# A change to a kernel

A Trainium2 kernel in raw Bass. Each change is traced through the code before it is run; then its result is given, and at the end why.

## The inputs

From the reference program:

~~~python
D_MODEL = 1024
BATCH = 1
SEQ = 128
DEPTH = 2
DEC_BATCH = 1
DEC_SEQ = 512
PAST_LEN = 128
GRID_W = 64
GLA_HEADS = 4
GLA_DK = 128
GLA_DV = 256
GLA_LOWRANK = 16
GLA_TAU = 16.0
GLA_CHUNK = 64
FNET_GROUPS = 4
FNET_DG = 128
PEER_HEADS = 8
PEER_NKEYS = 128
PEER_DQ = 256
PEER_TOPK = 16
PEER_EXPERTS = PEER_NKEYS * PEER_NKEYS
PEER_BLOCK = 128
ROPE_THETA = 10000.0
EPS = 1e-6
QK_W = GLA_HEADS * GLA_DK
V_W = GLA_HEADS * GLA_DV
F_W = FNET_GROUPS * FNET_DG
IN_W = 2 * QK_W + 2 * V_W + 2 * GLA_LOWRANK + F_W + 2 * D_MODEL
kernel_name = "hybrid_gla_fnet_peer_diffusion_step"
_drawn_inputs = setup_inputs
def setup_inputs(seed: int = 0) -> dict:
    key = jax.random.key(seed)
    ks = jax.random.split(key, 24)
    f32 = jnp.float32
    nrm = lambda k, shape, s: jax.random.normal(k, shape, f32) * s
    D = D_MODEL
    return {
        "x_prompt": nrm(ks[0], (BATCH, SEQ, D), 1.0),
        "x_sample": nrm(ks[1], (DEC_BATCH, DEC_SEQ, D), 1.0),
        "state_gla": nrm(ks[2], (DEC_BATCH, DEPTH, 2, GLA_HEADS, GLA_DK, GLA_DV), 2.0),
        "c": nrm(ks[3], (DEC_BATCH, D), 1.0),
        "c_ctx": nrm(ks[4], (D,), 1.0),
        "w_mod": nrm(ks[5], (DEPTH, D, 6 * D), 0.5 * D ** -0.5),
        "b_mod": nrm(ks[6], (DEPTH, 6 * D), 0.02),
        "norm1": 1.0 + nrm(ks[7], (DEPTH, D), 0.02),
        "w_in": nrm(ks[8], (DEPTH, D, IN_W), D ** -0.5),
        "w_af": nrm(ks[9], (DEPTH, GLA_LOWRANK, QK_W), GLA_LOWRANK ** -0.5),
        "b_af": nrm(ks[10], (DEPTH, QK_W), 0.1),
        "w_ab": nrm(ks[11], (DEPTH, GLA_LOWRANK, QK_W), GLA_LOWRANK ** -0.5),
        "b_ab": nrm(ks[12], (DEPTH, QK_W), 0.1),
        "gla_norm": 1.0 + nrm(ks[13], (DEPTH, V_W), 0.02),
        "w_gla_out": nrm(ks[14], (DEPTH, V_W, D), V_W ** -0.5),
        "w_four_out": nrm(ks[15], (DEPTH, F_W, D), F_W ** -0.5),
        "w_out": nrm(ks[16], (DEPTH, D, D), D ** -0.5),
        "norm2": 1.0 + nrm(ks[17], (DEPTH, D), 0.02),
        "w_query": nrm(ks[18], (DEPTH, D, PEER_HEADS * PEER_DQ), D ** -0.5),
        "sub_keys": nrm(ks[19], (DEPTH, PEER_HEADS, 2, PEER_NKEYS, PEER_DQ // 2), (PEER_DQ // 2) ** -0.5),
        "expert_u": nrm(ks[20], (DEPTH, PEER_EXPERTS, D), D ** -0.5),
        "expert_v": nrm(ks[21], (DEPTH, PEER_EXPERTS, D), 1.0),
        "final_norm": 1.0 + nrm(ks[22], (D,), 0.02),
    }
def setup_inputs(seed=0):
    import zlib
    import numpy as np
    out = dict(_drawn_inputs(seed))
    spreads = {}
    factors = {'state_gla': 2.973, 'gla_norm': 3.782, 'final_norm': 2.822}
    for name, (base, spread) in spreads.items():
        noise = np.random.default_rng([zlib.crc32(name.encode()), seed]).standard_normal(out[name].shape)
        drawn = base * np.exp(spread * noise) if base else spread * noise
        out[name] = __import__('jax').numpy.asarray(drawn.astype(out[name].dtype))
    for name, factor in factors.items():
        out[name] = (out[name] * factor).astype(out[name].dtype)
    return out
~~~

## The kernel

This version passes the check below. Parts that the changes do not touch are left out, as marked.

~~~python
from contextlib import ExitStack
import concourse.bass as bass
import numpy as np
from concourse import mybir
F32 = mybir.dt.float32
U32 = mybir.dt.uint32
ALU = mybir.AluOpType
ACT = mybir.ActivationFunctionType
AX_X = mybir.AxisListType.X
P = 128
D = 1024
KC = D // P
DEPTH = 2
TP, TS = 128, 512
T = TP + TS
CTX, LAT = 0, 1
N = (TP, TS)
NT = (TP // P, TS // P)
COLS = (slice(0, TP), slice(TP, T))
GRID_W = 64
# ... lines 21 to 28 left out
PH = 8
HH = PH // 2
NKEYS = 128
TOPK = 16
# ... lines 33 to 36 left out
PICKS = PH * TOPK
# ... lines 38 to 42 left out
GS = 4
U_RING, V_RING = (4, 6), (4, 4)
LAG = 2 * GS
# ... lines 46 to 57 left out
SLOTS = 4
WCOLS = 256
SLOT = KC * WCOLS * 4
MODS = 6 * D // WCOLS
MOD_FIRST = 4
MOD_RING = 3
def fill_order():
    order = []
    for l in range(DEPTH):
        for s in (CTX, LAT):
# ... lines 68 to 75 left out
            order += [("z", l, s, z, i) for z in range(KC) for i in range(4)]
            order += [("out", l, s, c) for c in range(KC)]
            order += [("query", l, s, h) for h in range(PH)]
# ... lines 79 to 85 stand in the diff
    for n, what in enumerate(FILLS):
        loads[n % SLOTS] += 1
        values.append(16 * loads[n % SLOTS])
    return values
FILL_VALUE = fill_values()
def constants():
# ... lines 92 to 102 left out
    row, col = tok // GRID_W, tok % GRID_W
# ... lines 104 to 118 left out
    lat = np.stack([np.cos(a5), -np.sin(a5)], 1) / np.sqrt(TS)
    lat = lat.reshape(4, P, 2, TS).transpose(1, 0, 2, 3).reshape(P, -1)
    ctx = np.stack([np.cos(a), -np.sin(a)], 1).reshape(P, -1) / np.sqrt(TP)
# ... lines 122 to 124 left out
def weave(*programs):
    waiting = []
    for n, program in enumerate(programs):
        at = next(program, None)
        if at is not None:
            waiting.append((at, n, program))
    while waiting:
        first = min(waiting, key=lambda w: w[:2])
        waiting.remove(first)
        at = next(first[2], None)
        if at is not None:
            waiting.append((max(at, first[0]), first[1], first[2]))
def clock(start, pace):
    return lambda x: start + pace * x
HEAD_US = 92.0
# ... lines 140 to 146 stand in the diff
    return LAT_AT + LAT_PLACE * p
def query_us(h, j):
    return 17.0 * h if h < LATE_HEADS else LATE_US + LATE_PACE * (2 * (h - LATE_HEADS) + j)
# ... lines 150 to 157 left out
def exp_group(u):
    first, pace = unit_piece(u)
    return -int(-(first + pace * PIECES[UNITS[LAT][u][2]][1] - 6.0) // GS) + 1
# ... lines 161 to 168 stand in the diff
def laid_out(inputs):
    f = {name: np.asarray(a) for name, a in inputs.items()}
    def chunks(w, width):
        l, rows, columns = w.shape
# ... lines 173 to 199 left out
def build(nc, x_prompt, x_sample, vectors, w_mod_first, w_mod_turned, cond_rows, w_qk, w_v, w_r, w_lr, w_u, w_zg, w_zf, w_gla_out, w_four_out, w_out,
# ... lines 201 to 204 left out
    def place(name, shape, dt=F32, at=None):
        n = int(np.prod(shape[1:])) * 4
        off = cursor[0] if at is None else at[0]
        t = nc.alloc_sbuf_tensor_at(name, shape, dt, offset=off)
        nxt = (off + n + 31) & ~31
        if at is None:
            cursor[0] = nxt
        else:
            at[0] = nxt
        return t
    cst = place("cst", [P, C_W])
    xT = place("xT", [P, KC, T])
    hT = place("hT", [P, KC, T])
# ... lines 218 to 229 left out
    wts_ctx = place("wts_ctx", [P, NT[CTX], PICKS])
    idx_ctx = place("idx_ctx", [P, NT[CTX], PICKS], U32)
    slots_at = cursor[0]
    zone = slots_at + SLOTS * SLOT
    end = nc.sbuf_usable_end
    slot, raw8, raw4 = [], [], []
    for i in range(SLOTS):
        at = slots_at + i * SLOT
# ... lines 238 to 240 left out
    def mix_area(s):
# ... lines 242 to 272 left out
        a.mT = place(f"mT_{tag}", [P, KC, n], at=[zone + 16 * n])
        a.end = zone + area_end
        return a
# ... lines 276 to 282 stand in the diff
        a.top = place(f"top_{tag}", [P, HH, 2, TOPK], at=at)
        a.ti = place(f"ti_{tag}", [P, HH, 2, TOPK], U32, at=at)
        a.tif = place(f"tif_{tag}", [P, 2, HH, TOPK], at=at)
        a.cand = place(f"cand_{tag}", [P, HH, NCAND], at=at)
        a.best = place(f"best_{tag}", [P, HH, TOPK], at=at)
        a.sel = place(f"sel_{tag}", [P, HH, TOPK], U32, at=at)
        a.parts_int = place(f"parts_int_{tag}", [P, 4, HH, TOPK], U32, at=at)
        a.parts = place(f"parts_{tag}", [P, 4, HH, TOPK], at=at)
        a.place_no = place(f"place_no_{tag}", [P, HH, TOPK], at=at)
        a.step = place(f"step_{tag}", [P, 2, HH, TOPK], at=at)
        a.rank_ab = place(f"rank_ab_{tag}", [P, 2, HH, TOPK], at=at)
        a.keyf = place(f"keyf_{tag}", [P, 2, HH, TOPK], at=at)
        a.bsum = place(f"bsum_{tag}", [P, HH], at=at)
        q = at if queries_at is None else queries_at
        a.qry = [place(f"qry{i}_{tag}", [P, 2, N[s]], at=q) for i in range(2)]
        a.skT = [place(f"skT{i}_{tag}", [P, 2, P], at=q) for i in range(2)]
        return a
    e = [area[LAT].end]
    choosing = [e[0]]
    peer = [peer_area(CTX, choosing, None)]
    peer[CTX].u = [place(f"ubuf{i}_ctx", [P, D], at=e) for i in range(U_RING[CTX])]
    peer[CTX].v = [place(f"vbuf{i}_ctx", [P, D], at=e) for i in range(V_RING[CTX])]
    acc = place("acc", [P, D], at=e)
    assert e[0] <= end, (e[0], end)
    m_at = [zone + 69632]
    crow = place("crow", [P, 2, D], at=m_at)
    modw = [place("modw0", [P, 2, D], at=m_at)]
    assert m_at[0] == area[LAT].end
    m_at = [choosing[0]]
    products = place("products", [P, D], at=m_at)
    modw.append(place("modw1", [P, 2, D], at=m_at))
# ... lines 314 to 320 stand in the diff
    assert q[0] <= area[CTX].end
    out_nat = [place(f"out_nat{t}", [P, D], at=[area[CTX].end + t * PH * 2 * P * 4]) for t in range(NT[LAT])]
    peer[LAT].wts = place("wts_lat", [P, NT[LAT], PICKS], at=e)
    peer[LAT].idx = place("idx_lat", [P, NT[LAT], PICKS], U32, at=e)
    xnat0 = place("xnat0", [P, KC, P], at=e)
    peer[LAT].u = [place(f"ubuf{i}_lat", [P, D], at=e) for i in range(U_RING[LAT])]
# ... lines 327 to 332 stand in the diff
    cos, sin = cst[:, C_COS:C_COS + TS], cst[:, C_SIN:C_SIN + TS]
    mask = [cst[:, C_MF:C_MF + 128].bitcast(U32), cst[:, C_MB:C_MB + 128].bitcast(U32)]
    reset = cst[:, C_RESET:C_RESET + TS]
    cdsd = cst[:, C_CDSD:C_CDSD + 256]
    with ExitStack() as ctx:
        pair = [ctx.enter_context(nc.psum_tensor(f"pair{i}", [P, D], F32)) for i in range(4)]
        ps = [pair[i // 2][:, (i % 2) * 512:(i % 2 + 1) * 512] for i in range(8)]
# ... lines 340 to 355 left out
        def sem(name):
            return ctx.enter_context(nc.semaphore(name))
# ... lines 358 to 360 left out
        s_skey = [sem(f"subkeys{i}_loaded") for i in range(2)]
        s_gu = [[sem(f"u_rows{i}_of{s}_gathered") for i in range(U_RING[s])] for s in range(2)]
        s_gv = [[sem(f"v_rows{i}_of{s}_gathered") for i in range(V_RING[s])] for s in range(2)]
        s_new, s_y = sem("new_state_stored"), sem("y_stored")
        s_set = sem("constants_set")
# ... lines 366 to 371 stand in the diff
        s_rs = [sem(f"rstd_of{s}") for s in range(2)]
        s_h = [sem(f"h_ready_of{s}") for s in range(2)]
# ... lines 374 to 386 left out
        s_x1 = [sem(f"x_mixed_of{s}") for s in range(2)]
        s_qm, s_qc, s_sm, s_sc = sem("query_mm"), sem("query_copied"), sem("score_mm"), sem("scores_copied")
        s_d, s_e, s_idx = sem("best_minus_max"), sem("best_exp"), sem("experts_chosen")
        s_xn, s_xnc = sem("x_natural"), sem("x_natural_copied")
        s_dot, s_gel, s_coef, s_diag = sem("dots_done"), sem("gelu_done"), sem("coef_ready"), sem("diagonals_ready")
        s_pv = [sem("ctx_v_rows_added"), sem("lat_v_rows_added")]
        s_on2 = sem("expert_out_copied")
        s_ot = [sem(f"expert_out_turned_of{s}") for s in range(2)]
        s_xu = [sem(f"tile_updated_of{s}") for s in range(2)]
# ... lines 396 to 398 left out
        def hold(eng, semaphore, value):
            if value > 0:
                eng.wait_ge(semaphore, value)
                eng.sem_inc(s_passed, 1)
        def need(eng, semaphore, value):
            if value > 0:
                eng.wait_ge(semaphore, value)
# ... lines 406 to 426 left out
        def tile_no(l, s, t):
            return l * NT[s] + t
# ... lines 429 to 450 left out
        def _(sp):
# ... lines 452 to 454 left out
            for f, what in enumerate(FILLS):
# ... lines 456 to 467 left out
                if kind == "qk":
# ... lines 469 to 472 left out
                    if h == 0:
                        sp.dma_start(area[s].wlr[:, :, :], w_lr[l, 0]).then_inc(s_wlr, 16)
# ... lines 475 to 486 left out
                elif kind == "z":
# ... lines 488 to 490 left out
                    if z == 0 and i == 3:
# ... lines 492 to 494 left out
                        sp.dma_start(area[s].table[:, :], fourier[:, TABLE_AT[s]:TABLE_AT[s] + TABLE_W[s]]).then_inc(s_table, 16)
# ... lines 496 to 500 left out
            sp.dma_start(y_prompt, hT[:, :, COLS[CTX]]).then_inc(s_y, 16)
            for k in range(0, KC, 2):
                hold(sp, s_h[LAT], 2 * DEPTH * KC + k + 2)
                sp.dma_start(y_sample[:, k:k + 2, :], hT[:, k:k + 2, COLS[LAT]]).then_inc(s_y, 16)
            hold(sp, s_y, 16 * (1 + KC // 2))
# ... lines 506 to 520 stand in the diff
                for p in range(p_end + lag):
                    if p < p_end:
# ... lines 523 to 528 stand in the diff
                            hold(pool, s_dot, place_of(l, s) + p - ring_u + 1)
                        pool.indirect_dma_start(peer[s].u[n % ring_u][:, :], None, u_rows, bass.IndirectOffsetOnAxis(
                            ap=index[:, p // PICKS, p % PICKS:p % PICKS + 1], axis=0)).then_inc(s_gu[s][n % ring_u], 16)
                    p -= lag
                    if p >= 0:
                        n = ring_no(l, s, p)
                        if p >= ring_v:
                            hold(pool, s_pv[s], n - ring_v + 1)
                        pool.indirect_dma_start(peer[s].v[n % ring_v][:, :], None, v_rows, bass.IndirectOffsetOnAxis(
# ... lines 538 to 548 stand in the diff
        def _(pe):
            def mm(out, lhsT, rhs, first, last):
                return pe.matmul(out, lhsT, rhs, start=first, stop=last)
# ... lines 552 to 562 left out
            def modulation(j):
                if j > 0:
                    turn_row(j - 1)
                pe.wait_ge(*loaded(("mod", j)))
                w = slot[slot_of(("mod", j))]
                for k in range(KC):
                    last = mm(ps[1][0:2, 0:WCOLS], scond[:, k, :], w[:, k, :], k == 0, k == KC - 1)
                last.then_inc(s_mod, 1)
            def mix(l, s, at):
                n, nt, b, a, i0 = N[s], NT[s], bank[s], area[s], 2 * l + s
                hs = [hT[:, k, COLS[s]] for k in range(KC)]
                half = lambda ap, j: ap[:, j * n:(j + 1) * n]
                yield at(-35.0)
                if s == CTX and l > 0:
                    pe.wait_ge(s_xnc, l * (NT[0] + NT[1]))
                need(pe, s_x1[1 - s], (l + s) * KC)
                if s == CTX and l > 0:
                    pe.wait_ge(s_sc, 2 * (2 * l) * PH)
# ... lines 581 to 730 left out
                for chunk in range(KC):
                    yield at(OUT_US + OUT_C_US * chunk)
                    pe.wait_ge(*loaded(("out", l, s, chunk)))
                    if chunk >= nb:
                        pe.wait_ge(s_x1[s], l * KC + chunk - nb + 1)
# ... lines 736 to 744 left out
                pe.wait_ge(s_x1[s], l * KC + KC)
# ... lines 746 to 748 left out
            def keys_loaded(l, s, h):
                pe.wait_ge(s_skey[h % 2], 16 * ((2 * l + s) * (PH // 2) + h // 2 + 1))
            def turn_x(l, s, t, dst):
                at = COLS[s].start + t * P
                for k in range(KC):
                    last = pe.transpose(dst[:, k * P:(k + 1) * P], hT[:, k, at:at + P], ident)
                last.then_inc(s_xn, 1)
            def turn_out(l, s, t, half, source):
                for k in range(4 * half, 4 * half + 4):
# ... lines 758 to 773 stand in the diff
                        need(pe, s_xu[LAT], 2 * tile_no(l, LAT, 0))
                    pe.wait_ge(*loaded(("query", l, s, h)))
                    w = slot[slot_of(("query", l, s, h))]
                    for j in range(2):
# ... lines 778 to 797 stand in the diff
                s, p1, n0 = LAT, peer[LAT], (2 * l + LAT) * PH
                def scores(h):
                    pe.wait_ge(s_qc, 2 * (n0 + h + 1))
# ... lines 801 to 808 left out
                def natural(t):
                    turn_x(l, s, t, pair[3 if t % 2 == 0 else 0])
                x0 = l * (NT[0] + NT[1]) + NT[0]
                for h in range(PH):
                    for j in range(2):
                        yield query_us(h, j)
                        if h == 0 and j == 0:
                            pe.wait_ge(s_x1[LAT], (l + 1) * KC)
# ... lines 817 to 819 left out
                        if h >= 1:
                            pe.wait_ge(s_qc, 2 * (n0 + h - 1) + j + 1)
                        else:
                            pe.wait_ge(s_xu[CTX], 2 * (l + 1))
# ... lines 824 to 843 left out
            def latent_sums(l):
                s, p1 = LAT, peer[LAT]
                groups = NT[s] * PICKS // GS
                per_tile = PICKS // GS
                for n in range(groups):
# ... lines 849 to 852 left out
                    if n % per_tile == 0 and t >= 1:
                        pe.wait_ge(s_on2, tile_no(l, s, t))
                    pe.wait_ge(s_diag, l * groups + n + 1)
                    for j in range(GS):
# ... lines 857 to 862 left out
                        last.then_inc(s_pv[s], 1)
                    if n % per_tile in (0, 4) and t >= 1:
                        half = n % per_tile // 4
                        if half:
                            pe.wait_ge(s_xu[s], 2 * tile_no(l, s, t - 1) + 1)
# ... lines 868 to 870 left out
                for half in range(2):
                    yield lat_added(groups) + 4.0 * half
                    t = NT[s] - 1
                    pe.wait_ge(s_on2, tile_no(l, s, t) + 1)
                    pe.wait_ge(s_xu[s], 2 * tile_no(l, s, t) + half)
                    turn_out(l, s, t, half, out_nat[t])
            def last_norm(s, at):
                yield at(0.0)
                pe.wait_ge(s_xnc, DEPTH * (NT[0] + NT[1]))
# ... lines 880 to 882 left out
            pe.wait_ge(s_cond, 1)
            for j in range(MOD_FIRST):
# ... lines 885 to 893 stand in the diff
        def _(act):
            def af(out, in_, fn, **kw):
                return nc.scalar.activation(out, in_, fn, **kw)
            def squares(s, chunk_ready, after_chunk=None):
                for k in range(KC):
                    if chunk_ready is not None:
                        need(act, s_x1[s] if chunk_ready[0] == 1 else s_x2[s], chunk_ready[1] + k + 1)
                    af(hT[:, k, COLS[s]], xT[:, k, COLS[s]], ACT.Square).then_inc(s_sq[s], 1)
                    if after_chunk is not None:
                        after_chunk(k)
            def rstd(s, norm_no, source):
# ... lines 905 to 908 left out
                af(rs[:, :], rs[:, :], ACT.Exp, scale=-0.5).then_inc(s_rs[s], 1)
            def mix(l, s, at):
# ... lines 911 to 1019 left out
                for k in range(KC):
                    yield at(OUT_US + OUT_C_US * k + 6.5)
                    act.wait_ge(s_x1[s], l * KC + k + 1)
                    af(hT[:, k, COLS[s]], xT[:, k, COLS[s]], ACT.Square).then_inc(s_sq[s], 1)
                yield at(NORM2_US + 7.0)
                rstd(s, 2 * l + 1, b.ss)
            def natural(l, s, t, source, dst):
                act.wait_ge(s_xn, l * (NT[0] + NT[1]) + s * NT[0] + t + 1)
                af(dst, source[:, :].rearrange("p (k n) -> p k n", k=KC), ACT.Copy).then_inc(s_xnc, 1)
            def in_place(s, t):
                at = COLS[s].start + t * P
                return hT[:, :, at:at + P]
# ... lines 1032 to 1063 stand in the diff
                def score_copies(h):
                    for q in range(2):
                        act.wait_ge(s_sm, 2 * (n0 + h) + q + 1)
                        af(p1.sc[:, 2 * q:2 * q + 2, h, :, :], ps[4 + q][:, :].rearrange("p (t j n) -> p t j n", t=2, j=2), ACT.Copy).then_inc(s_sc, 1)
                for h in range(PH):
                    for j in range(2):
                        yield 17.0 * h + 7.0 + 7.0 * j if h < LATE_HEADS else query_us(h, j) + 7.5
                        if j == 0:
                            need(act, s_sm, 2 * (n0 + h - 1) if h >= 2 else 0)
                        act.wait_ge(s_qm, 2 * (n0 + h) + j + 1)
                        af(p1.qry[h % 2][:, j, :], ps[j][:, :], ACT.Copy).then_inc(s_qc, 1)
                    if 1 <= h < LATE_HEADS:
                        yield score_us(h - 1) + 2.0
                        score_copies(h - 1)
                    if h == PART:
                        yield natural_us(0) + 2.5
                        natural(l, s, 0, pair[3], xnat0[:, :, :])
                    if h == LATE_HEADS - 1:
                        yield LAT_CHOOSE + LAT_CHOOSE_PACE * (PIECES[PART][1] + 1)
                        exps(l, s, 0)
                    if h >= LATE_HEADS - 1:
                        yield score_us(h) + 2.0
                        score_copies(h)
                for t in range(1, NT[s]):
                    yield natural_us(t) + 2.0
                    natural(l, s, t, pair[3 if t % 2 == 0 else 0], in_place(s, t))
# ... lines 1090 to 1099 stand in the diff
                        act.wait_ge(s_pv[s], l * NT[s] * PICKS + (n - 1) * GS)
                    for j in range(GS):
                        last = af(diag[n % 2][:, j, :], ident, ACT.Copy, scale=coef[n % 3][:, j:j + 1])
# ... lines 1103 to 1112 stand in the diff
                yield at(10.0)
                rstd(s, 2 * DEPTH, ps[4][:, 0:N[s]])
            act.wait_ge(s_set, 1)
            act.wait_ge(s_cols, 16)
            af(scond[:, :, 0], cols0[:, 8:16], ACT.Exp, scale=-1.0)
            af(scond[:, :, 1], cols0[:, 0:8], ACT.Exp, scale=-1.0).then_inc(s_econd, 1)
            act.wait_ge(s_crow, 16)
            af(csig[:, :, :], crow[:, :, :], ACT.Exp, scale=-1.0).then_inc(s_csig, 1)
            for j in range(MOD_FIRST):
                act.wait_ge(s_mod, j + 1)
# ... lines 1123 to 1131 stand in the diff
        @block.vector
        def _(dve):
            v = nc.vector
            tt, ts, stt = v.tensor_tensor, v.tensor_scalar, v.scalar_tensor_tensor
# ... lines 1136 to 1150 left out
            def norm_scale(l, a):
                dve.drain()
                stt(nscale[l][:, a, :, :], modT[l][:, 8 + 24 * a:16 + 24 * a, :], 1.0,
                    cols[l][:, 48 + 8 * a:56 + 8 * a].unsqueeze(2).to_broadcast([P, KC, 2]), ALU.add, ALU.mult)
# ... lines 1155 to 1166 stand in the diff
                    if j % 8 == 7:
                        first = 0 if (l, j) != (0, 7) else 2 * MOD_FIRST
                        chunks = slice(2 * j - 14 + first, 2 * j + 2)
                        dve.drain()
                        tt(modT[l][:, chunks, :], modT[l][:, chunks, :],
# ... lines 1172 to 1177 stand in the diff
                        yield at(2.0 * n + i)
                        mod_rows(m, i)
            def mix(l, s, at):
# ... lines 1181 to 1276 left out
                for z in range(KC):
# ... lines 1278 to 1284 left out
                    tt(a.mT[:, z, :], a.sg[0][:, :], a.sg[1][:, :], ALU.add).then_inc(s_mg, 1)
                for chunk in range(KC):
                    yield at(OUT_US + OUT_C_US * chunk + 6.0)
                    dve.wait_ge(s_out, z_no(l, s, chunk) + 1)
                    stt(xT[:, chunk, c], b.all[(4 * KC + chunk) % nb][:, 0:n], modT[l][:, 16 + chunk, s:s + 1], xT[:, chunk, c],
                        ALU.mult, ALU.add).then_inc(s_x1[s], 1)
# ... lines 1291 to 1297 stand in the diff
                sc = a.sc[:, t, h0:h0 + nh, :, :]
                count = iter(range(100))
# ... lines 1300 to 1373 left out
                dve.wait_ge(s_e, unit_no(l, s) + u + 1)
# ... lines 1375 to 1378 left out
                tt(a.wts[:, t, own].rearrange("p (h k) -> p h k", k=TOPK), a.best[:, hs, :],
                   a.bsum[:, hs].unsqueeze(2).to_broadcast([P, nh, TOPK]), ALU.mult).then_inc(s_idx, 1)
                dve.drain()
            def dot(l, s, p, x):
# ... lines 1383 to 1386 left out
                v.tensor_tensor_reduce(rows_of, x, rows_of, 1.0, 0.0, ALU.mult, ALU.add,
                                       araw[n % 3][:, p % GS:p % GS + 1]).then_inc(s_dot, 1)
            def coefficients(l, s, n):
                t, g = n // (PICKS // GS), n % (PICKS // GS)
                dve.wait_ge(s_gel, place_of(l, s) // GS + n + 1)
                return tt(coef[n % 3][:, :], gel[n % 3][:, :], peer[s].wts[:, t, g * GS:(g + 1) * GS], ALU.mult)
            def natural(s, t):
                at = COLS[s].start + t * P
                return hT[:, :, at:at + P]
            def update(l, s, t, half):
                dve.wait_ge(s_ot[s], 2 * tile_no(l, s, t) + half + 1)
                at = slice(COLS[s].start + t * P, COLS[s].start + (t + 1) * P)
                for k in range(4 * half, 4 * half + 4):
                    last = stt(xT[:, k, at], ps[0][:, (k % 4) * P:(k % 4 + 1) * P], modT[l][:, 40 + k, s:s + 1], xT[:, k, at],
                               ALU.mult, ALU.add)
                    if t == NT[s] - 1 and k < 4 * half + 3:
                        last.then_inc(s_x2[s], 1)
                last.then_inc(s_xu[s], 1)
# ... lines 1405 to 1416 stand in the diff
                        dot(l, s, p, natural(s, 0))
                    q = p - LAG
                    if q >= 0:
                        n, j, r = q // GS, q % GS, ring_no(l, s, q)
                        if j == 0:
                            coefficients(l, s, n)
                        dve.drain()
                        dve.wait_ge(s_gv[s][r % V_RING[s]], gathered(V_RING[s], r))
                        row = peer[s].v[r % V_RING[s]][:, :]
                        if q == 0:
                            last = ts(acc[:, :], row, coef[n % 3][:, j:j + 1], None, ALU.mult)
                        else:
# ... lines 1429 to 1435 stand in the diff
                yield from choose(l, s, 0, clock(LAT_CHOOSE, LAT_CHOOSE_PACE))
                picking, due = iter(()), None
                for p in range(NT[s] * PICKS):
                    t = p // PICKS
                    if p in UNIT_AT[s]:
                        picking, u = iter(()), UNIT_AT[s][p] + 1
                        if u < len(UNITS[s]):
                            first, pace = unit_piece(u)
                            picking = choose(l, s, u, clock(lat_place(first), pace * LAT_PLACE))
                        due = next(picking, None)
                    yield lat_place(p)
                    if p % PICKS == 0:
                        dve.wait_ge(s_xnc, l * (NT[0] + NT[1]) + NT[0] + t + 1)
                    dot(l, s, p, xnat0[:, :, :] if t == 0 else natural(s, t))
                    n = p // GS
                    if p % GS == 1 and n >= 1:
                        coefficients(l, s, n - 1).then_inc(s_coef, 1)
                    while due is not None and (due <= lat_place(p + 0.5) or p + 1 in UNIT_AT[s]):
                        due = next(picking, None)
                    g = n % per_tile
                    if t >= 1 and g in (3, 6) and p % GS == 3:
                        update(l, s, t - 1, (g - 3) // 3)
                yield lat_place(NT[s] * PICKS + 1)
                coefficients(l, s, groups - 1).then_inc(s_coef, 1)
                for half in range(2):
                    yield lat_added(groups) + 2.0 + 4.0 * half
                    update(l, s, NT[s] - 1, half)
# ... lines 1463 to 1471 left out
            ts(scond[:, :, :], scond[:, :, :], 1.0, None, ALU.add)
            dve.drain()
            v.reciprocal(scond[:, :, :], scond[:, :, :])
# ... lines 1475 to 1487 stand in the diff
                        dve.wait_ge(s_mt, MOD_FIRST)
                        n = 4 * MOD_FIRST
# ... lines 1490 to 1500 stand in the diff
def kernel(**inputs):
    import concourse.bacc as _bacc
    from concourse.bass_utils import run_bass_kernel_spmd as _run
# ... lines 1504 to 1514 left out
~~~

## The check

Each version is built for the chip and then run in the instruction-level simulator with its race detector on. The run must end, and the outputs must be finite and agree with the reference within bounds. A version can fail by a data race, a semaphore race, a deadlock, NaN or inf, wrong values, a read of memory that it has not written, or a refusal by the build. The simulator fills memory that was never written with NaN and refuses most reads of bytes that still belong to an earlier tile.

## Change 1, to the kernel above

~~~diff
--- before.py
+++ after.py
@@ -79,7 +79,7 @@
     return order
 FILLS = fill_order()
 MOD_ROWS = [(l, j) for l in range(DEPTH) for j in range(MODS) if l > 0 or j >= MOD_FIRST]
-MOD_EARLY, MOD_UNDER_CTX = MODS // 3 - MOD_FIRST, 36
+MOD_EARLY, MOD_UNDER_CTX, MOD_BEFORE_QUERIES = MODS // 3 - MOD_FIRST, 28, 36
 FILL = {what: n for n, what in enumerate(FILLS)}
 def fill_values():
     loads, values = SLOTS * [0], []
@@ -140,7 +140,8 @@
 FOURIER_US, MERGE_US, MERGE_Z_US, OUT_US, OUT_C_US, NORM2_US = 384.0, 412.0, 20.0, 574.0, 6.0, 624.0
 def head_us(h):
     return 16.0 + HEAD_US * h
-CTX_PLACE, CTX_AT, CTX_CHOOSE = 3.4, 195.0, 60.0
+CTX_AT, CTX_BEND, CTX_PLACE, CTX_PLACE_LATE, CTX_CHOOSE, CTX_CHOOSE_PACE = (195.0, 30.0), 480.0, (4.4, 6.0), (2.3, 2.3), 60.0, 3.0
+CTX_HEAD = 8.0
 LAT_PLACE, LAT_AT, LAT_CHOOSE, LAT_CHOOSE_PACE = 2.6, 80.0, 52.0, 1.2
 LATE_HEADS, LATE_US, LATE_PACE = 4, 84.0, 18.0
 def lat_place(p):
@@ -161,8 +162,13 @@
 EXP_AFTER = {exp_group(u): u for u in range(1, len(UNITS[LAT]))}
 def lat_added(n):
     return lat_place(GS * n + GS) + 8.0
-def ctx_place(p):
-    return CTX_AT + CTX_PLACE * p
+def ctx_place(l, p):
+    before_bend = int((CTX_BEND - CTX_AT[l]) / CTX_PLACE[l])
+    return CTX_AT[l] + CTX_PLACE[l] * min(p, before_bend) + CTX_PLACE_LATE[l] * max(p - before_bend, 0)
+LATE_CTX_US = 1195.0
+LATE_KEYS_AT = {int((LATE_CTX_US + 26.0 + CTX_HEAD * (h - 1) - LAT_AT) / LAT_PLACE) + 8 if h else
+                int((LATE_CTX_US - 10.0 - LAT_AT) / LAT_PLACE): h for h in range(PH) if h != 1}
+MOD_LATE_US = ctx_place(0, PICKS + LAG) + 14.0
 class Area:
     pass
 VECTORS = (("b_mod", 48), ("norm1", 8), ("norm2", 8), ("gla_norm", 8), ("b_af", 4), ("b_ab", 4))
@@ -276,7 +282,7 @@
     area = [mix_area(CTX), mix_area(LAT)]
     mrow = place("mrow", [2, WCOLS], at=[area[CTX].end - 1024])
     def peer_area(s, at, queries_at):
-        tag = ("ctx", "lat")[s]
+        tag = ("ctx", "lat")[s] if at[0] != zone else "late_ctx"
         a = Area()
         a.sc = place(f"sc_{tag}", [P, NT[s], PH, 2, P], at=at)
         a.hot = place(f"hot_{tag}", [P, HH, TOPK, TOPK], at=at)
@@ -314,7 +320,16 @@
     assert m_at[0] <= e[0]
     modw.append(place("modw2", [P, 2, D], at=[zone + 57344]))
     csig = place("csig", [P, 2, D], at=[zone + 32768])
-    peer[CTX].wts, peer[CTX].idx = wts_ctx, idx_ctx
+    m_at = [area[LAT].end]
+    crow_late = place("crow_late", [P, 2, D], at=m_at)
+    modw_late = [place(f"modw_late{i}", [P, 2, D], at=m_at) for i in range(MOD_RING)]
+    products_late = place("products_late", [P, D], at=m_at)
+    assert m_at[0] == e[0]
+    late_at = [zone]
+    late_context = peer_area(CTX, late_at, None)
+    assert late_at[0] <= area[CTX].end
+    for a in (peer[CTX], late_context):
+        a.wts, a.idx = wts_ctx, idx_ctx
     e = [area[CTX].end]
     q = [zone]
     peer.append(peer_area(LAT, e, q))
@@ -327,6 +342,9 @@
     peer[LAT].v = [place(f"vbuf{i}_lat", [P, D], at=e) for i in range(V_RING[LAT])]
     diag = [place(f"diag{i}", [P, GS, P], at=e) for i in range(2)]
     assert e[0] <= end, (e[0], end)
+    CONTEXT_BANK, CONTEXT_TURN = (0, 4), (0, 3)
+    def context_area(l):
+        return peer[CTX] if l == 0 else late_context
     ident = cst[:, C_ID:C_ID + 128]
     rotT = cst[:, C_ROT:C_ROT + 128]
     iota = cst[:, C_IOTA:C_IOTA + 128]
@@ -366,6 +384,7 @@
         s_econd, s_cond = sem("cond_exp"), sem("cond_ready")
         s_mod, s_mr, s_mt = sem("mod_mm"), sem("mod_row_copied"), sem("mod_turned")
         s_crow, s_csig, s_mdot = sem("cond_rows_loaded"), sem("cond_rows_exp"), sem("mod_rows_dotted")
+        s_csil = sem("cond_rows_ready")
         s_modw = [sem(f"mod_rows{i}_loaded") for i in range(MOD_RING)]
         s_sq = [sem(f"squares_of{s}") for s in range(2)]
         s_ss = [sem(f"square_sums_of{s}") for s in range(2)]
@@ -506,15 +525,18 @@
         @block.gpsimd
         def _(pool):
             pool.dma_start(crow[:, :, :], cond_rows).then_inc(s_crow, 16)
-            for m, (l, j) in enumerate(MOD_ROWS):
-                if m >= MOD_RING:
-                    hold(pool, s_mdot, m - MOD_RING + 1)
-                pool.dma_start(modw[m % MOD_RING][:, :, :], w_mod_turned[l, j]).then_inc(s_modw[m % MOD_RING], 16)
+            def load_mods(these, buffers):
+                for m in these:
+                    l, j = MOD_ROWS[m]
+                    if m >= MOD_RING and not MOD_UNDER_CTX <= m < MOD_UNDER_CTX + MOD_RING:
+                        hold(pool, s_mdot, m - MOD_RING + 1)
+                    pool.dma_start(buffers[m % MOD_RING][:, :, :], w_mod_turned[l, j]).then_inc(s_modw[m % MOD_RING], 16)
+            load_mods(range(MOD_UNDER_CTX), modw)
             def load_keys(l, s, heads):
                 for h in heads:
                     n = (2 * l + s) * PH + h
                     hold(pool, s_sm, 2 * (n - 1))
-                    pool.dma_start(peer[s].skT[h % 2][:, :, :], sub_keys[l, h]).then_inc(s_skey[h % 2], 16)
+                    pool.dma_start((context_area(l) if s == CTX else peer[s]).skT[h % 2][:, :, :], sub_keys[l, h]).then_inc(s_skey[h % 2], 16)
             def gather(l, s):
                 p_end, lag = NT[s] * PICKS, LAG
                 ring_u, ring_v, index = U_RING[s], V_RING[s], peer[s].idx
@@ -523,6 +545,10 @@
                         n = ring_no(l, s, p)
                         if s == LAT and p in UNIT_AT[s]:
                             hold(pool, s_idx, unit_no(l, s) + UNIT_AT[s][p] + 1)
+                        if (l, s) == (0, LAT) and p in LATE_KEYS_AT:
+                            if LATE_KEYS_AT[p] == 0:
+                                hold(pool, s_x1[CTX], 2 * KC)
+                            load_keys(1, CTX, [LATE_KEYS_AT[p]] if LATE_KEYS_AT[p] else [0, 1])
                         if s == LAT and p in (24, 36):
                             load_keys(l, s, [PH - 2 + (p - 24) // 12])
                         if p >= ring_u:
@@ -538,11 +564,21 @@
                             ap=index[:, p // PICKS, p % PICKS:p % PICKS + 1], axis=0)).then_inc(s_gv[s][n % ring_v], 16)
             for l in range(DEPTH):
                 hold(pool, s_x2[LAT], l * KC)
-                load_keys(l, CTX, range(PH))
+                if l == 0:
+                    load_keys(l, CTX, range(PH))
                 hold(pool, s_idx, unit_no(l, CTX) + 2)
                 gather(l, CTX)
+                if l == 0:
+                    hold(pool, s_xu[CTX], 2)
+                    pool.dma_start(crow_late[:, :, :], cond_rows).then_inc(s_crow, 16)
+                    load_mods(range(MOD_UNDER_CTX, MOD_UNDER_CTX + 2), modw_late)
+                    hold(pool, s_csil, 2)
+                    load_mods(range(MOD_UNDER_CTX + 2, MOD_BEFORE_QUERIES + 1), modw_late)
                 hold(pool, s_x1[LAT], (l + 1) * KC)
-                load_keys(l, LAT, range(PH - 2))
+                load_keys(l, LAT, range(2))
+                if l == 0:
+                    load_mods(range(MOD_BEFORE_QUERIES + 1, len(MOD_ROWS)), modw_late)
+                load_keys(l, LAT, range(2, PH - 2))
                 hold(pool, s_x2[CTX], (l + 1) * KC)
                 gather(l, LAT)
         @block.tensor
@@ -758,16 +794,17 @@
                     at = (k - 4 * half) * P
                     last = pe.transpose(ps[0][:, at:at + P], source[:, k * P:(k + 1) * P], ident)
                 last.then_inc(s_ot[s], 1)
-            def context_peer(l):
-                s, p0, n0 = CTX, peer[CTX], (2 * l + CTX) * PH
+            def context_queries(l, at):
+                s, p0, n0 = CTX, context_area(l), (2 * l + CTX) * PH
+                bank0 = CONTEXT_BANK[l]
                 def scores(h):
                     pe.wait_ge(s_qc, 2 * (n0 + h + 1))
                     keys_loaded(l, s, h)
                     for j in range(2):
-                        last = mm(ps[h % 2][:, j * P:(j + 1) * P], p0.qry[h % 2][:, j, :], p0.skT[h % 2][:, j, :], True, True)
+                        last = mm(ps[bank0 + h % 2][:, j * P:(j + 1) * P], p0.qry[h % 2][:, j, :], p0.skT[h % 2][:, j, :], True, True)
                     last.then_inc(s_sm, 2)
                 for h in range(PH):
-                    yield 20.0 + 7.0 * h
+                    yield at(20.0 + CTX_HEAD * h)
                     if h >= 2:
                         pe.wait_ge(s_sc, 2 * (n0 + h - 1))
                     elif h == 0:
@@ -778,20 +815,22 @@
                         for k in range(KC):
                             if h == 0 and j == 0:
                                 pe.wait_ge(s_h[s], (2 * l + 1) * KC + k + 1)
-                            last = mm(ps[h % 2][:, j * P:(j + 1) * P], w[:, k, j * P:(j + 1) * P], hT[:, k, COLS[s]], k == 0, k == KC - 1)
+                            last = mm(ps[bank0 + h % 2][:, j * P:(j + 1) * P], w[:, k, j * P:(j + 1) * P], hT[:, k, COLS[s]], k == 0, k == KC - 1)
                     last.then_inc(s_qm, 2)
                     if h >= 1:
-                        yield 20.0 + 7.0 * h + 6.0
+                        yield at(20.0 + CTX_HEAD * h + 6.0)
                         scores(h - 1)
-                yield 83.0
+                yield at(27.0 + CTX_HEAD * PH)
                 scores(PH - 1)
-                yield 86.0
+                yield at(30.0 + CTX_HEAD * PH)
                 pe.wait_ge(s_sc, 2 * (n0 + PH))
-                turn_x(l, s, 0, pair[0])
-                yield ctx_place(PICKS + LAG) + 3.0
+                turn_x(l, s, 0, pair[CONTEXT_TURN[l]])
+            def context_sums(l):
+                s = CTX
+                yield ctx_place(l, PICKS + LAG) + 3.0
                 pe.wait_ge(s_pv[s], (l + 1) * PICKS)
                 for half in range(2):
-                    yield ctx_place(PICKS + LAG) + 3.0 + 4.0 * half
+                    yield ctx_place(l, PICKS + LAG) + 3.0 + 4.0 * half
                     need(pe, s_xu[s], 2 * l + half if half else 0)
                     turn_out(l, s, 0, half, acc)
             def latent_queries(l):
@@ -885,9 +924,9 @@
                 modulation(j)
             turn_row(MOD_FIRST - 1)
             weave(mix(0, CTX, clock(0.0, 0.38)))
-            weave(mix(0, LAT, clock(85.0, 1.0)), context_peer(0))
-            weave(latent_queries(0), latent_sums(0), mix(1, CTX, clock(310.0, 1.6)))
-            weave(mix(1, LAT, clock(85.0, 1.0)), context_peer(1))
+            weave(mix(0, LAT, clock(85.0, 1.0)), context_queries(0, clock(0.0, 1.0)), context_sums(0))
+            weave(latent_queries(0), latent_sums(0), mix(1, CTX, clock(310.0, 1.32)), context_queries(1, clock(LATE_CTX_US, 1.0)))
+            weave(mix(1, LAT, clock(85.0, 1.0)), context_sums(1))
             weave(latent_queries(1), latent_sums(1), last_norm(CTX, clock(330.0, 1.5)))
             weave(last_norm(LAT, clock(0.0, 1.0)))
         @block.scalar
@@ -1032,32 +1071,36 @@
             def exps(l, s, u):
                 act.wait_ge(s_d, unit_no(l, s) + u + 1)
                 own = slice(0, UNITS[s][u][2])
-                af(peer[s].best[:, own, :], peer[s].best[:, own, :], ACT.Exp).then_inc(s_e, 1)
+                best = (context_area(l) if s == CTX else peer[s]).best
+                af(best[:, own, :], best[:, own, :], ACT.Exp).then_inc(s_e, 1)
             def gelu(l, s, n):
                 act.wait_ge(s_dot, place_of(l, s) + (n + 1) * GS)
                 af(gel[n % 3][:, :], araw[n % 3][:, :], ACT.Gelu_apprx_tanh).then_inc(s_gel, 1)
-            def context_peer(l):
-                s, p0, n0 = CTX, peer[CTX], (2 * l + CTX) * PH
+            def context_queries(l, at):
+                s, p0, n0 = CTX, context_area(l), (2 * l + CTX) * PH
+                bank0 = CONTEXT_BANK[l]
                 def score_copy(h):
                     act.wait_ge(s_sm, 2 * (n0 + h + 1))
-                    af(p0.sc[:, 0, h, :, :], ps[h % 2][:, 0:2 * P].rearrange("p (j n) -> p j n", j=2), ACT.Copy).then_inc(s_sc, 2)
+                    af(p0.sc[:, 0, h, :, :], ps[bank0 + h % 2][:, 0:2 * P].rearrange("p (j n) -> p j n", j=2), ACT.Copy).then_inc(s_sc, 2)
                 for h in range(PH):
-                    yield 20.0 + 7.0 * h + 5.0
+                    yield at(20.0 + CTX_HEAD * h + 5.0)
                     act.wait_ge(s_qm, 2 * (n0 + h + 1))
                     need(act, s_sm, 2 * (n0 + h - 1) if h >= 2 else 0)
-                    af(p0.qry[h % 2][:, :, :], ps[h % 2][:, 0:2 * P].rearrange("p (j n) -> p j n", j=2), ACT.Copy).then_inc(s_qc, 2)
+                    af(p0.qry[h % 2][:, :, :], ps[bank0 + h % 2][:, 0:2 * P].rearrange("p (j n) -> p j n", j=2), ACT.Copy).then_inc(s_qc, 2)
                     if h >= 1:
-                        yield 20.0 + 7.0 * h + 7.5
+                        yield at(20.0 + CTX_HEAD * h + 7.5)
                         score_copy(h - 1)
-                yield 84.5
+                yield at(28.5 + CTX_HEAD * PH)
                 score_copy(PH - 1)
-                yield 88.0
-                natural(l, s, 0, pair[0], in_place(s, 0))
+                yield at(32.0 + CTX_HEAD * PH)
+                natural(l, s, 0, pair[CONTEXT_TURN[l]], in_place(s, 0))
                 for u in range(2):
-                    yield CTX_CHOOSE + 63.0 * u + 3.0 * 15 + 2.0
+                    yield at(CTX_CHOOSE + CTX_CHOOSE_PACE * (21 * u + 15) + 2.0)
                     exps(l, s, u)
+            def context_sums(l):
+                s = CTX
                 for n in range(PICKS // GS):
-                    yield ctx_place(GS * n + GS) + 0.5
+                    yield ctx_place(l, GS * n + GS) + 0.5
                     gelu(l, s, n)
             def latent_queries(l):
                 s, p1, n0 = LAT, peer[LAT], (2 * l + LAT) * PH
@@ -1090,10 +1133,16 @@
             def latent_sums(l):
                 s = LAT
                 groups, per_tile = NT[s] * PICKS // GS, PICKS // GS
+                def sums_copied(t):
+                    act.wait_ge(s_pv[s], (tile_no(l, s, t) + 1) * PICKS)
+                    af(out_nat[t][:, :], pair[1][:, :], ACT.Copy).then_inc(s_on2, 1)
                 for n in range(groups):
                     t = n // per_tile
                     yield lat_place(GS * n + GS) + 0.3
                     gelu(l, s, n)
+                    if n % per_tile == 0 and t >= 1:
+                        yield lat_added(n - 1) + 7.5
+                        sums_copied(t - 1)
                     yield lat_place(GS * n + 6) + 0.2
                     act.wait_ge(s_coef, l * groups + n + 1)
                     if n >= 2:
@@ -1103,10 +1152,12 @@
                     last.then_inc(s_diag, 1)
                     if n in EXP_AFTER:
                         exps(l, s, EXP_AFTER[n])
-                    if n % per_tile == per_tile - 1:
-                        yield lat_added(n) + 7.5
-                        act.wait_ge(s_pv[s], (tile_no(l, s, t) + 1) * PICKS)
-                        af(out_nat[t][:, :], pair[1][:, :], ACT.Copy).then_inc(s_on2, 1)
+                yield lat_added(groups - 1) + 7.5
+                sums_copied(NT[s] - 1)
+            def late_conditions(at):
+                yield at(0.0)
+                act.wait_ge(s_crow, 32)
+                af(modw_late[0][:, :, :], crow_late[:, :, :], ACT.Exp, scale=-1.0).then_inc(s_csig, 1)
             def last_norm(s, at):
                 yield at(-5.0)
                 squares(s, (2, (DEPTH - 1) * KC))
@@ -1123,9 +1174,10 @@
                 need(act, s_mt, j)
                 af(mrow[:, :], ps[1][0:2, 0:WCOLS], ACT.Copy).then_inc(s_mr, 1)
             weave(mix(0, CTX, clock(0.0, 0.38)))
-            weave(mix(0, LAT, clock(85.0, 1.0)), context_peer(0))
-            weave(latent_queries(0), latent_sums(0), mix(1, CTX, clock(310.0, 1.6)))
-            weave(mix(1, LAT, clock(85.0, 1.0)), context_peer(1))
+            weave(mix(0, LAT, clock(85.0, 1.0)), context_queries(0, clock(0.0, 1.0)), context_sums(0),
+                  late_conditions(clock(MOD_LATE_US, 1.0)))
+            weave(latent_queries(0), latent_sums(0), mix(1, CTX, clock(310.0, 1.32)), context_queries(1, clock(LATE_CTX_US, 1.0)))
+            weave(mix(1, LAT, clock(85.0, 1.0)), context_sums(1))
             weave(latent_queries(1), latent_sums(1), last_norm(CTX, clock(330.0, 1.5)))
             weave(last_norm(LAT, clock(0.0, 1.0)))
             act.wait_ge(s_new, DEPTH * HEADS * 2 * 16)
@@ -1155,12 +1207,13 @@
                 dve.drain()
             def mod_rows(m, i):
                 l, j = MOD_ROWS[m]
+                buffers, rows, unused = (modw, crow, products) if m < MOD_UNDER_CTX else (modw_late, crow_late, products_late)
                 if i == 0:
                     dve.wait_ge(s_modw[m % MOD_RING], 16 * (m // MOD_RING + 1))
                 dve.drain()
-                row = modw[m % MOD_RING][:, i, :]
-                for q, result in ((0, products[:, :]), (1, row)):
-                    last = v.tensor_tensor_reduce(result, row, crow[:, q, :], 1.0, 0.0, ALU.mult, ALU.add,
+                row = buffers[m % MOD_RING][:, i, :]
+                for q, result in ((0, unused[:, :]), (1, row)):
+                    last = v.tensor_tensor_reduce(result, row, rows[:, q, :], 1.0, 0.0, ALU.mult, ALU.add,
                                                   modT[l][:, 2 * j + i, q:q + 1])
                 if i == 1:
                     last.then_inc(s_mdot, 1)
@@ -1172,6 +1225,17 @@
                            cols[l][:, chunks].unsqueeze(2).to_broadcast([P, 16 - first, 2]), ALU.add)
                         if j != 15:
                             norm_scale(l, j // 16)
+            def conditions(n, rows, exps):
+                dve.wait_ge(s_csig, n)
+                ts(exps[:, :, :], exps[:, :, :], 1.0, None, ALU.add)
+                dve.drain()
+                v.reciprocal(exps[:, :, :], exps[:, :, :])
+                dve.drain()
+                tt(rows[:, :, :], rows[:, :, :], exps[:, :, :], ALU.mult).then_inc(s_csil, 1)
+                dve.drain()
+            def late_conditions(at):
+                yield at(2.0)
+                conditions(2, crow_late, modw_late[0])
             def modulation(these, at):
                 for n, m in enumerate(these):
                     for i in range(2):
@@ -1291,7 +1355,7 @@
                 yield at(NORM2_US + 9.0)
                 norm(s, 2 * l + 1, lambda k: nscale[l][:, 1, k, s:s + 1], lambda k: modT[l][:, 24 + k, s:s + 1])
             def choose(l, s, u, at):
-                a = peer[s]
+                a = context_area(l) if s == CTX else peer[s]
                 t, h0, nh = UNITS[s][u]
                 hs = slice(0, nh)
                 own = slice(h0 * TOPK, (h0 + nh) * TOPK)
@@ -1405,12 +1469,14 @@
                 if t == NT[s] - 1:
                     dve.drain()
                     dve.sem_inc(s_x2[s], 1)
-            def context_peer(l):
+            def context_choices(l, at):
+                for u in range(2):
+                    first = CTX_CHOOSE + 21 * u * CTX_CHOOSE_PACE
+                    yield from choose(l, CTX, u, lambda x, first=first: at(first + CTX_CHOOSE_PACE * x))
+            def context_sums(l):
                 s = CTX
-                for u in range(2):
-                    yield from choose(l, s, u, clock(CTX_CHOOSE + 63.0 * u, 3.0))
                 for p in range(PICKS + LAG):
-                    yield ctx_place(p)
+                    yield ctx_place(l, p)
                     if p == 0:
                         dve.wait_ge(s_xnc, l * (NT[0] + NT[1]) + 1)
                     if p < PICKS:
@@ -1429,7 +1495,7 @@
                             last = stt(acc[:, :], row, coef[n % 3][:, j:j + 1], acc[:, :], ALU.mult, ALU.add)
                         last.then_inc(s_pv[s], 1)
                 for half in range(2):
-                    yield ctx_place(PICKS + LAG) + 6.0 + 4.0 * half
+                    yield ctx_place(l, PICKS + LAG) + 6.0 + 4.0 * half
                     update(l, s, 0, half)
             def latent_sums(l):
                 s, groups, per_tile = LAT, NT[LAT] * PICKS // GS, PICKS // GS
@@ -1475,13 +1541,7 @@
             dve.drain()
             tt(scond[:, :, 0], scond[:, :, 0], cols0[:, 8:16], ALU.mult)
             tt(scond[:, :, 1], scond[:, :, 1], cols0[:, 0:8], ALU.mult).then_inc(s_cond, 1)
-            dve.wait_ge(s_csig, 1)
-            ts(csig[:, :, :], csig[:, :, :], 1.0, None, ALU.add)
-            dve.drain()
-            v.reciprocal(csig[:, :, :], csig[:, :, :])
-            dve.drain()
-            tt(crow[:, :, :], crow[:, :, :], csig[:, :, :], ALU.mult)
-            dve.drain()
+            conditions(1, crow, csig)
             for m in range(MOD_EARLY):
                 for i in range(2):
                     if (m, i) == (MOD_EARLY - 1, 1):
@@ -1490,11 +1550,13 @@
                         tt(modT[0][:, 0:n // 2, :], ps[1][:, WCOLS:WCOLS + n].rearrange("p (n q) -> p n q", q=2),
                            cols[0][:, 0:n // 2].unsqueeze(2).to_broadcast([P, n // 2, 2]), ALU.add)
                     mod_rows(m, i)
-            weave(mix(0, CTX, clock(0.0, 0.38)), modulation(range(MOD_EARLY, MOD_UNDER_CTX), clock(-5.0, 2.9)))
-            weave(mix(0, LAT, clock(85.0, 1.0)), context_peer(0),
-                  modulation(range(MOD_UNDER_CTX, len(MOD_ROWS)), clock(12.0, 2.75)))
-            weave(latent_sums(0), mix(1, CTX, clock(310.0, 1.6)))
-            weave(mix(1, LAT, clock(85.0, 1.0)), context_peer(1))
+            weave(mix(0, CTX, clock(0.0, 0.38)), modulation(range(MOD_EARLY, MOD_UNDER_CTX), clock(-5.0, 3.6)))
+            weave(mix(0, LAT, clock(85.0, 1.0)), context_choices(0, clock(0.0, 1.0)), context_sums(0),
+                  late_conditions(clock(MOD_LATE_US, 1.0)),
+                  modulation(range(MOD_UNDER_CTX, MOD_BEFORE_QUERIES), clock(MOD_LATE_US + 6.0, 2.7)))
+            weave(latent_sums(0), modulation(range(MOD_BEFORE_QUERIES, len(MOD_ROWS)), clock(0.0, 2.7)),
+                  mix(1, CTX, clock(310.0, 1.32)), context_choices(1, clock(LATE_CTX_US, 1.0)))
+            weave(mix(1, LAT, clock(85.0, 1.0)), context_sums(1))
             weave(latent_sums(1), last_norm(CTX, clock(330.0, 1.5)))
             weave(last_norm(LAT, clock(0.0, 1.0)))
 _OUTS = [(P, KC, TP), (P, KC, TS), (1, DEPTH, 2, HEADS, P, DV)]
~~~

### Trace

1. Hunks in order.
- Constants: `MOD_UNDER_CTX` 36 to 28, new `MOD_BEFORE_QUERIES` 36, new clocks, `ctx_place(l, p)`, `LATE_KEYS_AT`, `MOD_LATE_US`.
- Memory: `crow_late`, `modw_late[0..2]`, `products_late` from `area[LAT].end`; `late_context` from `zone`; `context_area(l)`; banks `CONTEXT_BANK = (0, 4)`, `CONTEXT_TURN = (0, 3)`.
- Semaphore `s_csil`; second increment of `s_crow` and `s_csig`.
- gpsimd: `load_mods` in four parts; layer 1 context keys moved inside `gather(0, LAT)`.
- PE, ACT, DVE: `context_peer` split into queries (or choices) and sums; layer 1 queries and choices moved under the layer 0 latent sums.
- ACT `latent_sums`: the copy of a tile's sums moves behind the next group's gelu.
- DVE: `conditions`, `late_conditions`, `mod_rows` choosing its buffers.

2. Do the mod loads partition correctly? MODS = 6144/256 = 24, MOD_FIRST = 4, so `MOD_ROWS` holds 20 + 24 = 44 rows and MOD_EARLY = 8 - 4 = 4. Loads: 0..27, 28..29, 30..36, 37..43. Computations: 0..3, 4..27, 28..35, 36..43. All 44 are covered on both sides.

3. Are the mod ring semaphores right? The DVE waits `s_modw[m % 3] >= 16 * (m // 3 + 1)`. m=27 on slot 0 asks 160; m=28 on slot 1 asks 160; m=30 on slot 0 asks 176. Load 28 has no hold inside `load_mods`, and neither do 29 and 30. Slot 1's previous load is 25. Could loads 25 and 28 both be in flight on one semaphore? Load 28 comes after `hold(pool, s_xu[CTX], 2)`, met by the DVE's update, which follows `modulation(range(4, 28))` in an earlier weave. Those 28 rows have been waited for and dotted, so load 25 landed. Closed.

4. Does `modw_late[0]` serve two users? Slot 0 holds the exponentials first: m=30 is 30 % 3 = 0. Loads 28 and 29 go to buffers 1 and 2. `hold(pool, s_csil, 2)` precedes load 30, and the second `s_csil` increment is on the multiply that reads `exps`. Load 31 holds s_mdot 29, load 36 holds 34. DVE dots run 28..35 in this weave, so load 36 is reachable with no cycle. Loads 37..43 hold 35..41; 41 is produced in the next DVE weave.

5. Can the gpsimd queue jam at load 37..43? Before it come `hold(s_x1[LAT], KC)` and `load_keys(0, LAT, range(2))`. Load 43 holds s_mdot 41, from rows up to 40 in `modulation(range(36, 44), clock(0.0, 2.7))`, woven with `latent_sums(0)`. The latent sums start at `yield from choose(... LAT_CHOOSE = 52 ...)`. Rows have times 2.7 * (2n + i): n=4 at 21.6, n=7 i=1 at 40.5. All precede 52, so the DVE does not wait for latent scores before these rows. The keys of heads 2..5 load after this. Heads 0 and 1 are already loaded; PE and ACT do not wait for mod rows here before scores. No cycle.

6. Does the late storage fit and is it free? `crow_late` 8192 + three of 8192 + 4096 = 36864 bytes from `area[LAT].end`, with `assert m_at[0] == e[0]`. `e[0]` is the end after `peer_area(CTX)`, U ring 4 and V ring 4 (8 * 4096) and acc (4096): `choosing` starts at area[LAT].end, but `e = [area[LAT].end]` and `choosing = [e[0]]` is a separate list, so `e` takes ubuf 16384 + vbuf 16384 + acc 4096 = 36864. The equality holds exactly.

7. So `crow_late`, `modw_late` and `products_late` cover the context rings and acc. Are these dead? ring u0, u1 lie under `crow_late`, u2, u3 under late[0], v0, v1 under late[1], v2, v3 under late[2], acc under `products_late`. Loading starts after s_xu[CTX] >= 2, which follows the transposes of acc (s_ot) and all dots and sums. `products_late` is written by the DVE after that too: rows wait for loads. The old `peer[CTX]` choosing area begins at the same base (it overlaps the rings; choices end before the gathers through `s_idx`). `modw[1]` sits past `choosing`. `modw` rows 25..27 were dotted in the first weave. Closed.

8. Who takes that storage next? `peer[LAT]` after `area[CTX].end` may overlap the late buffers, and mod rows now run in the latent weave. The latent area is: `e = [area[CTX].end]`, sc, hot, top and so on, then wts, idx, xnat0, then the rings and `diag`. Sizes of peer_area(LAT): sc 4*8*2*128*4 = 32768; hot 4*16*16*4 = 4096; top, ti, tif 512 each; cand 4*NCAND*4; best, sel 256; parts_int, parts 1024; place_no 256; step, rank_ab, keyf 512 each; about 43 KiB. Then wts, idx 2048 each, xnat0 4096, about 51 KiB. Area[LAT].end is zone + at least 69632 + 8192 + 8192 = zone + 86016, exact by `assert m_at[0] == area[LAT].end`.

9. Where is area[CTX].end? `mrow` is at its end minus 1024, `q[0] <= area[CTX].end` with q = zone + 2 * 4096 + 2 * 1024 = zone + 10240 and more; `out_nat` at area[CTX].end + t*8192. mT_ctx is at zone + 16*128 = 2048. The late context area of about 8192 + 4096 + 1536 + cand + ... + qry 2048 + skT 2048 (near 23.5 KiB) must fit below it. `area_end` is in omitted lines, so the exact position cannot be formed. With an area[CTX] of 25 to 40 KiB, `peer[LAT]` rings begin near zone + 76 to 91 KiB, beside zone + 84 KiB where the late buffers begin. The latent u ring is 6 * 4096, v ring 16384.

10. What orders latent users of the late buffers' bytes? Gathers into the rings come in gpsimd program order after load 43, but load completion matters. The first u gathers hold `s_idx` unit 1, which comes from DVE choosing at 52 and later, after all mod rows are dotted in DVE order. Latent v gathers and `diag` follow. `wts`, `idx`, and the choosing scratch are DVE writes, after the rows on one queue, but for ACT's exp of `best`, which waits for `s_d`. `xnat0`, written by ACT at `natural_us(0)`, and `sc`, written by ACT, could reach the base only if area[CTX].end lies above zone + 84 - 51 = 33 KiB for `xnat0`, or 52 KiB for `sc`. ACT is not ordered after rows 36..43.

11. Does anything tie ACT's `xnat0` copy to those rows? It follows the scores of head PART - 1, whose keys are loaded before load 37; the keys of heads 2..5, loaded after load 43, which holds s_mdot 41, do not order it. Rows 41..43 (m=41 reads late[2], 42 late[0], 43 late[1]), `crow_late` and `products_late` can then still be in use. For the scores of heads 2 and later, splitting the key loads around the mods is a tie for two rows fewer than all. The only overlap would be at the lowest bytes, `crow_late`. Whether it exists rests on the omitted area sizes; `modw_late` placement there looks designed around it. Not shown as a fault.

12. Late context area, from zone, under the latent weave: `q` of peer[LAT] holds qry 4096 * 2 and skT 1024 * 2 at zone, and `area[CTX]` is used by mix(1, CTX). Layer 1 keys 0 and 1 load after `hold(s_x1[CTX], 2 * KC)`, meaning mix(1, CTX) is done merging mT; latent qry was read before mix(1, CTX) in PE order. ACT's sc writes follow s_qm. Mixed-area remnants such as new state stores are by then covered by left-out lines. `out_nat` starts at area[CTX].end, above.

13. Key counts: `keys_loaded(1, CTX, h)` asks 16 * (2 * 4 + h // 2 + 1). The order is now latent layer 0 keys 0..5, then 6 and 7 at p = 24, 36, then layer 1 keys. Key 0's place is int(1105/2.6) = 425; h=2 at int((1195+26+8-80)/2.6)+8 = 449; h=3 at 452; h=7 at 464. All are distinct, below 512. `load_keys` holds s_sm 2(n-1): for h=0, n=16 gives 30, for h=1 gives 32, all latent heads scored. For h=2, n=18 gives 34, head 0 scored.

14. Deadlock check around these holds: `gather` at p=449 waits for PE score 0, which needs s_qc of layer 1 head 0 and query weights. PE scores at about 1229; `lat_place(449)` is roughly 1247, and PE's latent sums before 1229 need gathers up to fewer places: v lags 8, so v rows to 440 are issued, place 1224 and `lat_added` adds 8+. PE group n with lat_added(n) = 80 + 2.6(4n+4) + 8 before 1229 needs 4n+4 <= 438. Closed. For h=7, score 5 at 1195+20+48+6 = 1269 permits 4n+4 <= 454 against v up to 456. The +8 matches LAG. p=425: s_x1[CTX] at the mix end, 310 + 1.32 * (574+48) = 1131; v to 416 issued, and 4n+4 <= 401 needed.

15. Banks 4 and 5 for layer 1 queries, pair[3] (banks 6, 7) for the turn: latent sums use pair[1] and turn_out ps[0]; context mixing banks must be finished. `pe.wait_ge(s_h...)` orders the first query after the norm that reads b.ss. last_norm and rstd(LAT) use ps[4] only at the end. mix(1, LAT) starts after `s_xnc`? Its wait is in left-out lines for s == CTX with l > 0: `s_xnc >= l * 5` and `s_sc >= 2 * (2 * l) * PH`. LAT mixing follows in PE order, yet ACT must have read pair[3] and banks 4, 5; `need(pe, s_x1[1 - s], (l + s) * KC)` = 16 for LAT does not cover those reads.

16. Does anything make mix(1, LAT) on PE wait for ACT's last score copy and natural(1, CTX)? Score copies are awaited by `pe.wait_ge(s_sc, 2 * (n0 + PH))` before `turn_x`. The pair[3] read by `natural` increments s_xnc to 6. mix(1, LAT) waits on `hT` squares from ACT, issued after the earlier weave; the first PE step sums squares (s_sq) after ACT's natural copy in queue order. ACT is strict FIFO, so the read is past. Closed.

17. DVE acc for layer 1: `context_sums(1)` writes acc and the context rings inside mix(1, LAT); gpsimd's `gather(1, CTX)` holds `s_x2[LAT]` 8, so latent sums are over and these rings are free. `hold(s_idx, unit_no(1, CTX) + 2)`: layer 1 context units must count in order. The DVE now runs context choices (from about 1255) interleaved with latent choices (layer 0). unit_no orders context before latent within a layer, and layer 1 context after layer 0 latent. The last latent choice must precede the first context choice; it must finish before its own places, which begin at p=448 at about 1245. Choices for layer 1 start at 1255. Kept in order, and likewise s_d and s_e.

18. ACT's exp order: `EXP_AFTER` for the last latent unit lies at about 1198, before the context exps at 1302 and 1365. Moved copy `sums_copied(t-1)` at group n=32: gelu(32) waits for dots to 132, independent of the copy. PE's wait s_on2 at n=32 needs the copy, then the diag of 32 follows it on ACT. Diag(31) is issued before. No cycle.

19. Late context queries on ACT use `natural(1, CTX)` into hT context columns; PE queries read hT earlier, with turn_x before. Its s_xn value 1*5+0+1 = 6 follows 5 from the latent turns, which are done early in the weave. hT[CTX] is not rewritten by mix(1, LAT).

20. Forecast: counts, rings and time order close everywhere they are printed. The riskiest new access is the late condition and modulation storage over the context rings and acc, closed by `hold(pool, s_xu[CTX], 2)` and by `hold(pool, s_csil, 2)`. The remaining doubt is the overlap of `xnat0` or `sc` with `crow_late`, which rests on left-out sizes. A pass is the more likely result, with a race as the alternative.

Verdict before the run: it passes the check (chance of passing: 66 in 100).

### Result

The version deadlocked.

~~~text
DeadlockException: Deadlock detected!
simulate(): machine quiescent with 11 timeline(s) still parked — deadlock:
  Core 0: PE waits for DVE, DVE waits for ACT, ACT waits for PE.
  Core 0: PE is stuck at I-18781 (EventSemaphore, just before kernel.py:587): tile_updated_of1 (Sem217) is 6 and must be >= 8. DVE I-30959 (TensorScalarPtr, kernel.py:1464) would add 1, but comes 398 instructions after I-30537, where DVE is stuck; 9 more instructions would add to it.
  Core 0: DVE is stuck at I-30537 (TensorTensor, kernel.py:1456): gelu_done (Sem208) is 141 and must be >= 142. ACT I-24385 (Activation, kernel.py:935) would add 1, but comes 2 instructions after I-24382, where ACT is stuck; 178 more instructions would add to it.
  Core 0: ACT is stuck at I-24382 (EventSemaphore, just before kernel.py:935): query_mm (Sem198) is 32 and must be >= 34. PE I-18804 (Matmult, kernel.py:587) would add 2, but comes 16 instructions after I-18781, where PE is stuck; 23 more instructions would add to it.
  Core 0: PL is stuck at I-701
~~~

## Trying a fix

PE waits for `tile_updated_of1` 8, which is `2 * tile_no(1, LAT, 0)` from `context_queries(1)` at head 0. Change 1 put those queries at 1195 + 20 = 1215, inside the layer 0 latent weave. The value 8 needs both halves of all four tiles. `update(0, LAT, 3, half)` comes only after the last group, and `lat_added(groups)` is about 1430. The same PE queue must first add the remaining groups and turn that tile. ACT meanwhile stands at `query_mm` 34, which head 0 gives, with two instructions left to the gelu that DVE awaits. The wait guarded bank 0, but these queries now use banks 4 and 5. It also stood ahead of `mix(1, LAT)`, so it moves to the boundary before that weave instead of disappearing or waiting for `turn_out`. The Pool line is cut.

~~~diff
--- before.py
+++ after.py
@@ -808,6 +808,4 @@
                     if h >= 2:
                         pe.wait_ge(s_sc, 2 * (n0 + h - 1))
-                    elif h == 0:
-                        need(pe, s_xu[LAT], 2 * tile_no(l, LAT, 0))
                     pe.wait_ge(*loaded(("query", l, s, h)))
                     w = slot[slot_of(("query", l, s, h))]
@@ -927,4 +925,5 @@
             weave(mix(0, LAT, clock(85.0, 1.0)), context_queries(0, clock(0.0, 1.0)), context_sums(0))
             weave(latent_queries(0), latent_sums(0), mix(1, CTX, clock(310.0, 1.32)), context_queries(1, clock(LATE_CTX_US, 1.0)))
+            pe.wait_ge(s_xu[LAT], 2 * NT[LAT])
             weave(mix(1, LAT, clock(85.0, 1.0)), context_sums(1))
             weave(latent_queries(1), latent_sums(1), last_norm(CTX, clock(330.0, 1.5)))
~~~

Head 0 no longer waits for work behind it in its own queue. At the new place both last `turn_out` halves are issued and the DVE updates need nothing later from PE, so 8 is reachable, and bank 0 stays guarded. The interleaving of late keys, scores and gathers closes by arithmetic but was never run past this point. The left-out weight fills and the reuse of `pair[3]` and `zone` could hide a second fault. A pass is more likely. Chance of passing: 70 in 100.

The patched version passed the check.

The run confirms that moving the wait ends the deadlock and that the check finds no second fault; the patched version was not run on a chip. The patch keeps the order that PE had before change 1, where this wait came at 20 and `mix(1, LAT)` began at 50. The next printed write that names `ps[0]` is `turn_out` in `context_sums(1)`. Whether `mix(1, LAT)` writes that bank earlier, and so needs the wait at its start, rests on left-out lines.

## Why change 1 failed

The rule is in the code and the message: a wait may not precede, on its engine, work that its own producer needs. Before the change `context_peer(1)` ran in the weave after `latent_sums(0)`, so the last `turn_out` was already issued on PE when this wait was reached. A chip would hang too: each engine waits on a semaphore with the needed increment behind another engine's stall in program order.

The trace in hindsight. Step 14 went wrong. It tested only the gpsimd holds ("PE score 0, which needs s_qc of layer 1 head 0 and query weights") and closed, leaving out the query's own first wait. Step 15 examined banks 4 and 5 without asking what the h = 0 wait protected. The diff shows `elif h == 0:` as context, and the next line is printed in the kernel. Comparing its value with the `update(l, s, NT[s] - 1, half)` at the end of `latent_sums` would have shown the cycle.

Step 20 repeated the error when it said that time order closes everywhere it is printed. Step 13 also misplaced two heads' keys: int(1157 / 2.6) + 8 is 453 for head 3, not 452, and int(1189 / 2.6) + 8 is 465 for head 7, not 464. Step 11 called the tie two rows short of all, but `s_mdot` 41 leaves three, rows 41 to 43. Step 15 placed the `s_xnc` and `s_sc` waits of `mix` in left-out lines, but they are printed. None of these slips changes the outcome here. The overlap left open in steps 11 and 20 is not what stopped the run, and the patched version, which leaves that layout alone, passed.

To carry over. When a block moves earlier into another engine weave, evaluate every wait it carries along, unchanged lines included, and check that nothing its producer needs stands, on any engine, behind that wait or behind work that depends on what the moved block does after it. If the block changes PSUM banks, make sure that the next write to the old bank is still guarded.
